# A change to a kernel

A Trainium2 kernel in raw Bass for eight cores. Each change is traced through the code before it is run; then its result is given, and at the end why.

## The inputs

From the reference program:

~~~python
D_MODEL = 1024
BATCH = 16
SEQ = 2048
DEPTH = 1
CHUNK = 64
Q_BLOCK = 128
MIX_WIDTH = D_MODEL
LRU_WIDTH = MIX_WIDTH // 2
LRU_BLOCKS = 8
LRU_BLOCK_DIM = LRU_WIDTH // LRU_BLOCKS
LRU_CONV = 4
LRU_C = 8.0
DIFF_WIDTH = MIX_WIDTH - LRU_WIDTH
DIFF_HEADS = 4
DIFF_VDIM = DIFF_WIDTH // DIFF_HEADS
DIFF_QK = DIFF_VDIM // 2
REL_BUCKETS = 32
REL_MAX_DIST = 128
FFN_MULT = 3
D_FF = FFN_MULT * D_MODEL
FFN_CONV = 3
EPS = 1e-6
SUBLN_EPS = 1e-5
NEG_INF = -1e30
IN_COLS = 2 * LRU_WIDTH + 2 * DIFF_WIDTH + DIFF_WIDTH
kernel_name = "hymba_rglru_diffattn_convffn"
def setup_inputs(seed: int = 0) -> dict:
    key = jax.random.key(seed)
    ks = jax.random.split(key, 24)
    f32 = jnp.float32
    nrm = lambda k, shape, sc: jax.random.normal(k, shape, f32) * sc
    a_c = jax.random.uniform(ks[8], (DEPTH, LRU_WIDTH), f32, 0.9, 0.999)
    a = a_c ** (1.0 / LRU_C)
    lru_lambda = jnp.log(a) - jnp.log1p(-a)
    return {
        "x": nrm(ks[0], (BATCH, SEQ, D_MODEL), 1.0),
        "norm1_g": 1.0 + nrm(ks[1], (DEPTH, D_MODEL), 0.02),
        "w_in": nrm(ks[2], (DEPTH, D_MODEL, IN_COLS), D_MODEL ** -0.5),
        "lru_conv_w": nrm(ks[3], (DEPTH, LRU_CONV, LRU_WIDTH), LRU_CONV ** -0.5),
        "lru_conv_b": nrm(ks[4], (DEPTH, LRU_WIDTH), 0.01),
        "lru_wa": nrm(ks[5], (DEPTH, LRU_BLOCKS, LRU_BLOCK_DIM, LRU_BLOCK_DIM), LRU_BLOCK_DIM ** -0.5),
        "lru_ba": nrm(ks[6], (DEPTH, LRU_BLOCKS, LRU_BLOCK_DIM), 0.01),
        "lru_wx": nrm(ks[7], (DEPTH, LRU_BLOCKS, LRU_BLOCK_DIM, LRU_BLOCK_DIM), LRU_BLOCK_DIM ** -0.5),
        "lru_bx": nrm(ks[9], (DEPTH, LRU_BLOCKS, LRU_BLOCK_DIM), 0.01),
        "lru_lambda": lru_lambda,
        "diff_lq1": nrm(ks[10], (DEPTH, DIFF_QK), 0.1),
        "diff_lk1": nrm(ks[11], (DEPTH, DIFF_QK), 0.1),
        "diff_lq2": nrm(ks[12], (DEPTH, DIFF_QK), 0.1),
        "diff_lk2": nrm(ks[13], (DEPTH, DIFF_QK), 0.1),
        "diff_subln_g": 1.0 + nrm(ks[14], (DEPTH, DIFF_VDIM), 0.02),
        "rel_bias": nrm(ks[15], (REL_BUCKETS, DIFF_HEADS), 0.5),
        "w_out": nrm(ks[16], (DEPTH, MIX_WIDTH, D_MODEL), MIX_WIDTH ** -0.5),
        "norm2_g": 1.0 + nrm(ks[17], (DEPTH, D_MODEL), 0.02),
        "ffn_w_up": nrm(ks[18], (DEPTH, D_MODEL, 2 * D_FF), D_MODEL ** -0.5),
        "ffn_conv_w": nrm(ks[19], (DEPTH, FFN_CONV, D_FF), FFN_CONV ** -0.5),
        "ffn_conv_b": nrm(ks[20], (DEPTH, D_FF), 0.01),
        "ffn_w_down": nrm(ks[21], (DEPTH, D_FF, D_MODEL), D_FF ** -0.5),
        "final_norm_g": 1.0 + nrm(ks[22], (D_MODEL,), 0.02),
    }
~~~

## The kernel

This version passes the check below. Parts that the changes do not touch are left out, as marked.

~~~python
import itertools
import math
from contextlib import ExitStack
import numpy as np
import concourse.bass as bass
import concourse.mybir as mybir
from concourse.bass_utils import run_bass_kernel_spmd
F32 = mybir.dt.float32
BF16 = mybir.dt.bfloat16
AF = mybir.ActivationFunctionType
ALU = mybir.AluOpType
AX = mybir.AxisListType
NCORES = 8
D = 1024
G = 512
NT = 4
# ... lines 17 to 21 left out
def act_us(n, src="ps", ptr=0, acc=False):
    return (0.051 if src == "ps" else 0.093) + n / 1200.0 + 0.093 * ptr + (0.12 if acc else 0.0)
def dve_us(n, fast=1, ptr=0, acc=False):
    return 0.068 + n / 960.0 / fast + 0.06 * ptr + (0.1 if acc else 0.0)
class Buf:
    __slots__ = ("name", "w", "r", "ew", "er")
    def __init__(self, name=""):
        self.name = name
        self.w = None
        self.r = []
        self.ew = None
        self.er = {}
class Pool_:
    def __init__(self, name, n, psum=False):
        self.name = name
        self.n = n
        self.psum = psum
        self.bufs = [Buf("%s%d" % (name, i)) for i in range(n)]
# ... lines 40 to 46 stand in the diff
        self.cls = cls
        self.slots = None
        self.users = set()
        self.left = 0
        self.w = None
        self.r = []
        self.done = 0.0
    @property
    def s(self):
        return self.slots[0]
class Node:
    __slots__ = ("i", "alts", "fn", "reads", "writes", "preds", "succs", "npred", "pri", "tab", "vts", "dma",
                 "fin", "eng", "ready", "tag", "opens", "visit", "stg", "soft")
class Sched:
    NDS = 32
    def __init__(self, nc, stack):
        self.nc = nc
        self.eng = {"pe": nc.tensor, "act": nc.scalar, "dve": nc.vector, "pool": nc.gpsimd, "sp": nc.sync}
# ... lines 65 to 72 left out
        self.dpool = {"sp": list(range(0, 24)), "pool": list(range(24, 32))}
        self.dnext = {"sp": 0, "pool": 0}
        self.waited = {k: {} for k in self.eng}
        self.nodes = []
        self.pri = 0
    def node(self, alts, fn, reads=(), writes=(), tab=None, dma=0, pri=None, tag="", after=(), behind=(), visit=None, soft=()):
# ... lines 79 to 82 left out
        n.reads = list(reads)
        n.writes = list(writes)
# ... lines 85 to 87 left out
        n.dma = dma
        n.pri = self.pri if pri is None else pri
# ... lines 90 to 93 left out
        n.stg = ""
        n.soft = set()
        n.preds.update(m.i for m in behind)
# ... lines 97 to 116 left out
        n.soft = {m.i for m in soft} - n.preds
# ... lines 118 to 126 left out
    def op(self, eng, cost, fn, reads=(), writes=(), **kw):
        return self.node({eng: cost}, fn, reads, writes, **kw)
    def schedule(self, policy):
# ... lines 130 to 137 left out
        free = {e: 0.0 for e in engs}
# ... lines 139 to 141 left out
        left = {}
# ... lines 143 to 173 left out
        while placed < len(nodes):
            best = None
            for e in engs:
# ... lines 177 to 181 left out
                for n in av:
# ... lines 183 to 187 left out
                    sl = []
# ... lines 189 to 202 left out
                    if e == "act" and n.tab is not None and n.tab != cur_tab:
                        tt = t + (6.0 if left.get(cur_visit, 0) else 1.4)
                    key = (tt, n.pri, n.i)
                    if cb is None or key < cb[0]:
                        cb = (key, n, sl, t)
                if cb is not None and (best is None or cb[0] < best[0]):
                    best = (cb[0], cb[1], cb[2], cb[3], e)
            if best is None:
                held = {v for n in nodes if n.fin is None for v in n.vts if v.slots}
                said = ["%s%s held for %s" % (v.pool.name, v.slots, [
                    (i, nodes[i].stg, nodes[i].tag, [(p, nodes[p].stg, nodes[p].tag) for p in nodes[i].preds
                                                     if nodes[p].fin is None], [o.pool.name for o in nodes[i].opens])
                    for i in sorted(v.users) if nodes[i].fin is None][:2]) for v in held]
                raise RuntimeError("no node can be placed:\n" + "\n".join(sorted(said)))
            _, n, sl, t, e = best
            n.eng = e
            hold = n.alts[e]
            if e == "act" and n.tab is not None:
                if n.tab != cur_tab:
                    hold += 1.4
                cur_tab = n.tab
                if n.visit is not None:
                    cur_visit = n.visit
                    left[n.visit] -= 1
# ... lines 227 to 233 stand in the diff
            for v, s in sl:
                v.slots = s
                for j in s:
                    v.pool.owner[j] = v
            for v in n.vts:
                v.left -= 1
                v.done = max(v.done, n.fin)
                if v.left == 0:
                    for j in v.slots:
                        v.pool.owner[j] = None
                        v.pool.free_at[j] = v.done + SEM
            for a in n.alts:
                avail[a].remove(n)
            for s in n.succs:
                m = nodes[s]
                m.npred -= 1
                r = free[e] - slack.get(e, 0.0) if e == "pe" and "pe" in m.alts else n.fin + SEM
                if r > m.ready and n.i not in m.soft:
                    m.ready = r
                if m.npred == 0:
                    if m.tag == "qk":
                        attn[1] += 1
                    for a in m.alts:
                        avail[a].append(m)
            if n.tag == "qk":
                attn[1] -= 1
                attn[2] += 1
            elif n.tag == "pv":
# ... lines 262 to 268 left out
    def _deps(self, eng, reads, writes):
# ... lines 270 to 282 left out
        for s, v in need.items():
            if eng == "pe" and s == ("e", "pe"):
                continue
            if self.waited[eng].get(s, 0) >= v:
# ... lines 287 to 290 left out
    def _emit_node(self, n):
        reads, writes = [], []
# ... lines 293 to 304 left out
        if n.dma:
            pool_ = self.dpool[eng]
# ... lines 307 to 310 left out
            if prev and self.waited[eng].get(s, 0) < prev:
                self.waited[eng][s] = prev
                waits.append((s, prev))
            self.dcount[i] += 16
            tok = (s, self.dcount[i])
            self.prog[eng].append((n.fn, waits, s, 16))
        else:
            self.ecount[eng] += 1
            tok = (("e", eng), self.ecount[eng])
            self.prog[eng].append((n.fn, waits, tok[0], 1))
# ... lines 321 to 327 left out
    def wait_all_dma(self, eng):
        waits = [(("d", i), c) for i, c in enumerate(self.dcount) if c]
        self.prog[eng].append((None, waits, None, 0))
# ... lines 331 to 367 left out
def pack_params(inp):
# ... lines 369 to 385 left out
    kk = np.arange(128)[:, None]
# ... lines 387 to 417 left out
def build(nseq, S, pk_off, npar, nsmall, st_off, nst):
    NG = S // G
    NKT = S // 128
# ... lines 421 to 428 left out
    stg_d = nc.dram_tensor("stage", [128, nst], F32, kind="ExternalInput").ap()
    out_d = nc.dram_tensor("out", [ntok, D], F32, kind="ExternalOutput").ap()
    SLAB, NSLAB = _slab_table()
    x1_d = nc.dram_tensor("x1", [ntok, D], F32).ap()
    wsl_d = nc.dram_tensor("wslab", [NSLAB, 128, 2048], BF16).ap()
    NRA, NRF, NPT, NXR = 4, 4, 3, 5
    with ExitStack() as st:
        S_ = Sched(nc, st)
        T = lambda name, shape, dt: st.enter_context(nc.sbuf_tensor(name, shape, dt))
        prm = T("prm", [128, npar], F32)
        ringA = T("ringA", [128, NRA, 2048], BF16)
        ringF = T("ringF", [128, NRF, 2048], BF16)
        KT = T("KT", [128, max(NG, 4), 4, G], BF16)
        Va = T("Va", [128, max(NKT, 16), 4, 130], BF16)
        xr = T("xr", [128, NXR, 1024], F32)
        xf = T("xf", [128, NT, 1024], F32)
        hb = T("hb", [128, 2, 1024], BF16)
        hT = T("hT", [128, 8, G], BF16)
        hT2 = T("hT2", [128, 8, G], BF16)
        qT = T("qT", [128, 4, G], BF16)
        mixT = T("mixT", [128, 8, G], BF16)
        aT = T("aT", [128, 24, G], BF16)
        gg = T("gg", [128, 4, G], BF16)
# ... lines 452 to 454 left out
        xc = T("xc", [128, 2, G], F32)
        xcb = T("xcb", [128, G], BF16)
        thr = T("thr", [128, G], F32)
        thi = T("thi", [128, G], F32)
        la2 = T("la2", [128, G], F32)
        lhalo = T("lhalo", [128, 4, 3], F32)
        lstate = T("lstate", [128, 4], F32)
        PT = T("PT", [128, NPT, 2, G], BF16)
        acp = T("acp", [128, 8, 129], F32)
        ob = T("ob", [128, 2, NT, 128], BF16)
        facc = T("facc", [128, 3, G], F32)
        raw = T("raw", [128, 3, G + 3], F32)
        fhalo = T("fhalo", [128, 24, 2], F32)
# ... lines 468 to 474 stand in the diff
        P_xr = Pool_("xr", NXR)
        P_xf = Pool_("xf", NT)
        P_fa = Pool_("facc", 3)
# ... lines 478 to 484 stand in the diff
        stg_vt = VT(P_xf, n=2)
        def sv(name):
            o, n = st_off[name]
            return xf[:, stg_vt.s:stg_vt.s + 2, :].rearrange("p a b -> p (a b)")[:, o:o + n]
# ... lines 489 to 491 left out
        def smalloc(name, n):
# ... lines 493 to 495 left out
            b_sm[name] = Buf(name)
# ... lines 497 to 503 left out
        for kind in ("n1", "n2", "nf"):
            for par in range(2):
                for t in range(NT):
# ... lines 507 to 513 stand in the diff
        b_stage = [stg_vt, b_stg2]
        b_hT = [Buf() for t in range(NT)]
        b_hT2 = [Buf() for t in range(NT)]
        b_acp = Buf()
        b_qT = [Buf() for h in range(4)]
        b_KT = [[Buf() for g in range(NG)] for h in range(4)]
        b_V = [Buf() for j in range(NKT)]
        b_mix = [Buf() for k in range(8)]
        b_aT = [Buf() for k in range(24)]
        b_gg = [Buf() for c in range(4)]
        b_bdw = Buf()
        b_ident = Buf()
        b_xcb, b_thr, b_thi, b_la2 = [Buf() for n in range(4)]
        b_lhalo, b_lcorr, b_ltmp, b_ltok = Buf(), Buf(), Buf(), Buf()
        b_lhaloc = [Buf() for c in range(4)]
        b_lstate = [Buf() for c in range(4)]
        b_fhalo = [Buf() for k in range(24)]
        b_fcorr, b_ftmp = Buf(), Buf()
        op = S_.op
        node = S_.node
        bank = lambda v: psum[:, v.s, :]
        S_.pri = 0
        ngrp = nseq * NG
        groups = [(sq, g) for sq in range(nseq) for g in range(NG)]
        def x_rows(gi, t):
            seq, g = groups[gi]
            r0 = seq * S + g * G + t * 128
            return slice(r0, r0 + 128)
        def load_x(src_d, gi, t, tile, pool_, reads=(), **kw):
            v = VT(pool_)
            v.ld = node({"sp": 0.1}, lambda e: e.dma_start(out=tile[:, v.s, :], in_=src_d[x_rows(gi, t), :]), reads=list(reads),
                     writes=[v], dma=524288, tag="ldx", **kw)
            return v
        node({"sp": 0.1}, lambda e: e.dma_start(out=prm[:, 0:nsmall], in_=par_d[:, 0:nsmall]), writes=[b_prm],
             dma=nsmall * 512, tag="prm", pri=-9)
# ... lines 549 to 551 left out
        node({"sp": 0.1}, lambda e: e.dma_start(out=stg_v()[:, 0:128], in_=stg_d[:, 0:128]), writes=[stg_vt, idn],
             dma=128 * 512, tag="stg", pri=-8.5)
        node({"sp": 0.1}, lambda e: e.dma_start(out=stg_v()[:, 128:nst], in_=stg_d[:, 128:nst]), reads=[stg_vt],
             writes=[b_stg2], dma=(nst - 128) * 512, tag="stg", pri=-4.99)
        node({"sp": 0.1}, lambda e: e.dma_start(out=prm[:, nsmall:npar], in_=par_d[:, nsmall:npar]), writes=[b_prmb],
             dma=(npar - nsmall) * 512, tag="prm", pri=-4.5)
# ... lines 558 to 578 left out
        op("act", 0.2, lambda e: e.activation(out=smv("tmp4"), in_=pv("llam"), func=AF.Exp, scale=-1.0),
           reads=[b_prm], writes=[b_sm["tmp4"]], tab="E")
        op("act", 0.2, lambda e: e.activation(out=smv("tmp4"), in_=smv("tmp4"), func=AF.Ln, bias=1.0, scale=1.0),
           reads=[b_sm["tmp4"]], writes=[b_sm["tmp4"]], tab="E")
        for nm, src, f, rb in (("cneg", smv("tmp4"), -8.0, "tmp4"), ("c2neg", smv("tmp4"), -16.0, "tmp4"),
                               ("nba", pv("lba"), -1.0, None), ("nbx", pv("lbx"), -1.0, None),
                               ("subg2", pv("subg"), 1.0 - LAMBDA_INIT, None)):
            op("dve", 0.15, lambda e, nm=nm, src=src, f=f: e.tensor_scalar(out=smv(nm), in0=src, scalar1=f, scalar2=None,
                                                                           op0=ALU.mult),
               reads=[b_sm[rb] if rb else b_prm], writes=[b_sm[nm]])
        op("dve", 1.2, lambda e: e.tensor_tensor(
            out=pv("biasT").rearrange("p (h q) -> p h q", h=4), in0=pv("biasT").rearrange("p (h q) -> p h q", h=4),
# ... lines 591 to 646 stand in the diff
            def sq(e):
                xs = xr[:, v.s, :]
                if e is nc.scalar:
                    return e.activation(out=hb[:, h.s, :], in_=xs, func=AF.Square, scale=1.0 / 32.0,
# ... lines 651 to 653 left out
            node({"act": act_us(1024, "sb", acc=True), "dve": dve_us(1024, acc=True)}, sq, reads=[v],
                 writes=[h, b_sm[ssn]], tag="sq")
            rstd(ssn, rsn, 1, EPS)
            def nrm(e):
                xs = xr[:, v.s, :]
                if e is nc.scalar:
                    return e.activation(out=hb[:, h.s, :], in_=xs, func=AF.Identity, scale=smv(rsn))
                return e.tensor_scalar(out=hb[:, h.s, :], in0=xs, scalar1=smv(rsn), scalar2=None, op0=ALU.mult)
            node({"act": act_us(1024, "sb", ptr=1), "dve": dve_us(1024, fast=2, ptr=1)}, nrm,
                 reads=[v, b_sm[rsn]], writes=[h], tag="nrm")
            p = VT(P_ps)
            def tr(e):
                pbf = bank(p).bitcast(BF16)
# ... lines 667 to 673 stand in the diff
               reads=[p, b_prm], writes=[b_dst[t]], tag="trE")
        def rstd(ssn, rsn, n, eps):
            op("dve", 0.15, lambda e: e.tensor_scalar(out=smv(ssn, 0, n), in0=smv(ssn, 0, n), scalar1=eps, scalar2=None,
                                                      op0=ALU.add),
# ... lines 678 to 681 left out
        MMC = 8 * 0.216
        def mm_fm(slabs, cc, src, b_src, after=(), behind=()):
            p = VT(P_ps)
            def part(hf):
                def f(e):
                    w = slabs[hf][1]()
                    for kk in range(4):
                        last = e.matmul(bank(p), lhsT=w[:, kk, cc * 128:(cc + 1) * 128], rhs=src[:, hf * 4 + kk, :],
                                        start=(hf == 0 and kk == 0), stop=(hf == 1 and kk == 3))
# ... lines 691 to 697 stand in the diff
            p = VT(P_ps)
            def part(hf):
                def f(e):
                    w = slabs[hf][1]()
                    for kk in range(4):
                        last = e.matmul(bank(p), lhsT=src[:, k0 + hf * 4 + kk, t * 128:(t + 1) * 128], rhs=w[:, kk, :],
                                        start=(hf == 0 and kk == 0), stop=(hf == 1 and kk == 3))
# ... lines 705 to 714 stand in the diff
                    return e.activation(out=dst, in_=s(), func=AF.Copy, scale=1.0 if scale is None else scale)
# ... lines 716 to 722 stand in the diff
                v = x0[t] if gi == 0 else load_x(x_d, gi, t, xr, P_xr, after=[b_hT[t]] if gi > 1 else [])
                norm_tile("n1", xi, t, v, hT, b_hT, "g1T")
# ... lines 725 to 748 stand in the diff
               soft=[p.pe])
            def f(e):
                o = raw[:, r_.s, 3:3 + G]
                return e.activation(out=o, in_=bank(p), func=AF.Copy) if e is nc.scalar else e.tensor_copy(out=o, in_=bank(p))
            node({"act": act_us(512), "dve": dve_us(512)}, f, reads=[p], writes=[r_], tag="raw")
            node(HALO, lambda e: e.tensor_copy(out=halo, in_=raw[:, r_.s, 3 + G - n:3 + G]), reads=[r_], writes=[b_halo],
               tag="halo")
            return r_
        def conv(r_, n, tile, v, w_ap, b_ap, out, b_out):
            def first(e):
                o, i = tile[:, v.s, :], raw[:, r_.s, 3:3 + G]
                if e is nc.scalar:
                    return e.activation(out=o, in_=i, func=AF.Identity, scale=w_ap[:, n:n + 1], bias=b_ap)
                return e.tensor_scalar(out=o, in0=i, scalar1=w_ap[:, n:n + 1], scalar2=b_ap, op0=ALU.mult, op1=ALU.add)
            node(CONV1, first, reads=[r_, b_prm], writes=[v], tag="conv")
            for k in range(n - 1, -1, -1):
                last = k == 0 and out is not None
                nd = op("dve", dve_us(512, ptr=1), lambda e, k=k, last=last: e.scalar_tensor_tensor(
                    out=out if last else tile[:, v.s, :], in0=raw[:, r_.s, 3 - n + k:3 - n + k + G], scalar=w_ap[:, k:k + 1],
# ... lines 768 to 770 left out
        CONV1 = {"pool": 1.1, "dve": dve_us(512, fast=2, ptr=2), "act": act_us(512, "sb", ptr=2)}
        HALO = {"pool": 0.35, "dve": 0.13}
        def stage_L(gi):
            seq, g = groups[gi]
            first = (g == 0)
            pr = S_.pri
# ... lines 777 to 783 stand in the diff
                w_ap = lw[:, c, :]
                r_ = conv_in(p, 3, lhalo[:, c, :], b_lhaloc[c])
                x_ = VT(P_xc)
                ends.append(conv(r_, 3, xc, x_, w_ap, pv("lcb", c, c + 1), None, None))
                op("pool", 0.8, lambda e, x_=x_: e.tensor_copy(out=xcb[:], in_=xc[:, x_.s, :]), reads=[x_],
                   writes=[b_xcb])
                pr_, pi_ = VT(P_ps), VT(P_ps)
                op("pe", 0.25, lambda e, c=c, pr_=pr_: e.matmul(bank(pr_), lhsT=bdw[:, 0, c, :], rhs=xcb[:], start=True,
                                                               stop=True), reads=[b_bdw, b_xcb], writes=[pr_, b_ltok])
                gate = [op("pe", 0.25, lambda e, c=c, pi_=pi_: e.matmul(bank(pi_), lhsT=bdw[:, 1, c, :], rhs=xcb[:], start=True,
                                                               stop=True), reads=[b_bdw, b_xcb, b_ltok], writes=[pi_])]
                def A(dst, b_dst, src, b_src, func, cost, **kw):
                    extra = kw.pop("extra", [])
                    op("act", cost, lambda e: e.activation(out=dst, in_=src() if callable(src) else src, func=func, **kw),
                       reads=b_src + extra, writes=[b_dst], tab="E", tag="lru")
                s1 = act_us(512, "sb")
                sp_ = act_us(512, "sb", ptr=1)
                A(thr[:], b_thr, lambda pr_=pr_: bank(pr_), [pr_], AF.Exp, act_us(512, ptr=1), scale=-1.0,
                  bias=smv("nba", c, c + 1), extra=[b_sm["nba"]])
                A(thi[:], b_thi, lambda pi_=pi_: bank(pi_), [pi_], AF.Exp, act_us(512, ptr=1), scale=-1.0,
                  bias=smv("nbx", c, c + 1), extra=[b_sm["nbx"]])
                A(thr[:], b_thr, thr[:], [b_thr], AF.Ln, s1, bias=1.0, scale=1.0)
                A(thi[:], b_thi, thi[:], [b_thi], AF.Ln, s1, bias=1.0, scale=1.0)
                A(thr[:], b_thr, thr[:], [b_thr], AF.Exp, s1, scale=-1.0)
                A(la2[:], b_la2, thr[:], [b_thr], AF.Exp, sp_, scale=smv("c2neg", c, c + 1), extra=[b_sm["c2neg"]])
                A(thr[:], b_thr, thr[:], [b_thr], AF.Exp, sp_, scale=smv("cneg", c, c + 1), extra=[b_sm["cneg"]])
                A(la2[:], b_la2, la2[:], [b_la2], AF.Ln, s1, bias=1.0, scale=-1.0)
                op("dve", dve_us(512), lambda e: e.scalar_tensor_tensor(out=thi[:], in0=la2[:], scalar=0.5, in1=thi[:],
                                                                        op0=ALU.mult, op1=ALU.subtract),
                   reads=[b_la2], writes=[b_thi], tag="lru")
                A(thi[:], b_thi, thi[:], [b_thi], AF.Exp, s1)
                op("dve", dve_us(512), lambda e, x_=x_: e.tensor_tensor(out=thi[:], in0=thi[:], in1=xc[:, x_.s, :],
# ... lines 816 to 820 left out
                   reads=[b_thr, b_thi, b_lstate[c], b_ltok], writes=[b_la2], tag="lru")
                op("dve", 0.12, lambda e, c=c: e.tensor_copy(out=lstate[:, c:c + 1], in_=la2[:, G - 1:G]),
                   reads=[b_la2], writes=[b_lstate[c]], tag="lru")
                op("pool", 1.2, lambda e, c=c: e.tensor_tensor(out=mixT[:, c, :], in0=gg[:, c, :], in1=la2[:], op=ALU.mult),
# ... lines 825 to 831 stand in the diff
                                                                        func=AF.Gelu_apprx_tanh),
                   reads=[p], writes=[b_gg[c]], tab="G", tag="gg", visit=visit)
        def stage_B(gi):
            seq, g = groups[gi]
            nj = g * NT + NT
            pr0 = S_.pri
            for h in range(4):
                S_.pri = pr0 + h
                acc = [VT(P_ps, cls="acc") for _ in range(3)]
                region = lambda il, c: ((c * 4 + il) // 3, ((c * 4 + il) % 3) * 130, c * 4 + il)
                for j in range(nj):
                    i0 = max(0, j - g * NT)
                    N = (NT - i0) * 128
                    gk = j // NT
                    s = VT(P_ps, n=2, cls="qk")
                    def qk(e, s=s, j=j, N=N, h=h, i0=i0):
                        for c in range(2):
# ... lines 849 to 855 stand in the diff
                    boff, wn = 0, 0
                    if d0 == 0:
                        boff, wn = 0, (256 if i0 < NT - 1 else 128)
                    elif d0 == 1:
                        boff, wn = 128, 128
                    if wn:
                        bias_ap = pv("biasT", h * 256 + boff, h * 256 + boff + wn)
                        op("dve", dve_us(2 * wn), lambda e, s=s, wn=wn, bias_ap=bias_ap: e.tensor_tensor(
# ... lines 864 to 866 left out
                    pt = VT(P_pt)
                    op("act", act_us(2 * N, ptr=1), lambda e, s=s, pt=pt, N=N, h=h: e.activation(
                        out=PT[:, pt.s, :, 0:N], in_=psum[:, s.s:s.s + 2, 0:N], func=AF.Exp,
                        bias=pv("farb", h, h + 1)),
                       reads=[s, b_prm], writes=[pt], tab="E", tag="exp")
                    def pvm(e, pt=pt, i0=i0, h=h, j=j, acc=acc):
                        for c in range(2):
                            for il in range(i0, NT):
                                ab, off, rr = region(il, c)
                                last = e.matmul(psum[:, acc[ab].s, off:off + 129],
                                                lhsT=PT[:, pt.s, c, (il - i0) * 128:(il - i0 + 1) * 128],
# ... lines 878 to 884 stand in the diff
                D_ = lambda cost, fn, reads, writes: op("dve", cost, fn, reads=reads, writes=writes, tag="an")
                D_(0.15, lambda e: e.reciprocal(out=smv("rs").rearrange("p (r o) -> p r o", o=1), in_=acp[:, :, 128:129]),
                   [b_acp], [b_sm["rs"]])
                D_(0.15, lambda e: e.tensor_scalar(out=smv("rs2n"), in0=smv("rs", 4, 8), scalar1=smv("neglam"),
# ... lines 889 to 892 left out
                bc = lambda ap: ap.unsqueeze(2).to_broadcast([128, NT, 128])
                D_(dve_us(512), lambda e: e.tensor_tensor(out=O1, in0=O1, in1=bc(smv("rs", 0, 4)), op=ALU.mult),
                   [b_sm["rs"]], [b_acp])
                D_(dve_us(512), lambda e: e.tensor_tensor(out=O2, in0=O2, in1=bc(smv("rs2n")), op=ALU.mult),
                   [b_sm["rs2n"]], [b_acp])
                D_(dve_us(512), lambda e: e.tensor_tensor(out=O1, in0=O1, in1=O2, op=ALU.add), [], [b_acp])
                D_(dve_us(512), lambda e: e.scalar_tensor_tensor(out=O2, in0=O1, scalar=1.0 / 128.0, in1=O1, op0=ALU.mult,
                                                                 op1=ALU.mult), [], [b_acp])
                D_(dve_us(512), lambda e: e.tensor_reduce(out=smv("sso"), in_=O2, axis=AX.X, op=ALU.add),
                   [b_acp], [b_sm["sso"]])
                rstd("sso", "rstdo", NT, SUBLN_EPS)
                o = VT(P_ob)
                D_(dve_us(512), lambda e, o=o: e.tensor_tensor(out=ob[:, o.s, :, :], in0=O1, in1=bc(smv("rstdo")),
                                                               op=ALU.mult),
                   [b_acp, b_sm["rstdo"]], [o])
                p = VT(P_ps)
                def tr(e, o=o, p=p):
                    pbf = bank(p).bitcast(BF16)
# ... lines 911 to 917 stand in the diff
                        return e.activation(out=mixT[:, 4 + h, :], in_=src, func=AF.Identity, scale=smv("subg2"))
                    return e.tensor_scalar(out=mixT[:, 4 + h, :], in0=src, scalar1=smv("subg2"), scalar2=None, op0=ALU.mult)
                node({"act": act_us(512, ptr=1), "dve": dve_us(512, ptr=1)}, ev, reads=[p, b_sm["subg2"]],
                     writes=[b_mix[4 + h]], tag="trE")
            S_.pri = pr0
            return [first_qk]
# ... lines 924 to 930 stand in the diff
                for c2 in range(2):
                    p = mm_tm(sl[c2], t, mixT, b_mix, soft=[v.ld])
                    def add(e, c2=c2, v=v, p=p):
                        xs = xr[:, v.s, c2 * 512:(c2 + 1) * 512]
                        return e.tensor_tensor(out=xs, in0=bank(p), in1=xs, op=ALU.add)
                    op("dve", dve_us(512), add, reads=[p], writes=[v], tag="res")
                node({"sp": 0.1}, lambda e, v=v, t=t: e.dma_start(out=x1_d[x_rows(gi, t), :], in_=xr[:, v.s, :]), reads=[v],
                     writes=[b_x1[gi][t]], dma=524288, tag="stx")
                norm_tile("n2", xi, t, v, hT2, b_hT2, "g2T")
        def stage_F1(gi):
            seq, g = groups[gi]
            xi = gi % 2
            tok0 = seq * S + g * G
            first = (g == 0)
            pr = S_.pri
            fw = pv("fcw").rearrange("p (c k) -> p c k", c=24)
            if first:
                op("pool", 0.6, lambda e: e.memset(fhalo[:], 0.0), writes=b_fhalo)
            cur = None
# ... lines 950 to 956 stand in the diff
                a_ = VT(P_fa)
                n = conv(r_, 2, facc, a_, fw[:, fc, :], pv("fcb", fc, fc + 1), aT[:, fc, :], b_aT[fc])
                convs.append(n)
            return units, convs
        def stage_F2(gi, convs, visit):
            pr = S_.pri
            for k in range(6):
                op("act", act_us(2048, "sb"), lambda e, k=k: e.activation(
                    out=aT[:, 4 * k:4 * k + 4, :], in_=aT[:, 4 * k:4 * k + 4, :], func=AF.Gelu_apprx_tanh),
                   reads=[], writes=b_aT[4 * k:4 * k + 4], tab="G", tag="gelu", behind=[convs[19]] if gi + 1 < ngrp else [],
# ... lines 967 to 973 stand in the diff
                   reads=[p], writes=[b_aT[fc]], tag="val")
        def stage_F3(gi, gates):
            pr = S_.pri
# ... lines 977 to 983 stand in the diff
                            xs = xf[:, v.s, c2 * 512:(c2 + 1) * 512]
                            return e.tensor_tensor(out=xs, in0=bank(p), in1=xs, op=ALU.add)
                        op("dve", dve_us(512), add, reads=[p], writes=[vx[t]], tag="res")
            for t in range(NT):
                v = vx[t]
                ssn, rsn = "ssnf%d%d" % (gi % 2, t), "rsnf%d%d" % (gi % 2, t)
                h = VT(P_hb)
                def sq(e, h=h, v=v, ssn=ssn):
                    if e is nc.scalar:
                        return e.activation(out=hb[:, h.s, :], in_=xf[:, v.s, :], func=AF.Square, scale=1.0 / 32.0,
# ... lines 994 to 996 left out
                node({"act": act_us(1024, "sb", acc=True), "dve": dve_us(1024, acc=True)}, sq, reads=[v],
                     writes=[h, b_sm[ssn]], tag="fin")
                rstd(ssn, rsn, 1, EPS)
                op("dve", dve_us(1024, ptr=1), lambda e, v=v, rsn=rsn: e.scalar_tensor_tensor(
                    out=xf[:, v.s, :], in0=xf[:, v.s, :], scalar=smv(rsn), in1=pv("gfb"), op0=ALU.mult, op1=ALU.mult),
                   reads=[b_sm[rsn], b_prmb], writes=[v], tag="fin")
                node({"sp": 0.1}, lambda e, v=v, t=t: e.dma_start(out=out_d[x_rows(gi, t), :], in_=xf[:, v.s, :]), reads=[v],
# ... lines 1004 to 1009 stand in the diff
            cum = 0.0
            for n in ns:
                n.stg = "%s%d" % (f.__name__[6:], args[0])
                n.pri = period + f0 + (f1 - f0) * cum / tot
                cum += n.alts.get("pe", 0.0)
            return out
        FR = dict(N=(-0.22, -0.18), A=(-0.18, -0.05), F1=(0.0, 0.33), G=(0.335, 0.34), F2=(0.34, 0.67), F3=(0.67, 1.0),
                  L=(0.42, 0.6), B=(-0.06, 0.55), C=(0.68, 0.9))
        paced(-6, 0, 1, stage_N, 0)
        paced(-5, 0, 0.3, stage_G, 0, (), "g")
        paced(-5, 0.1, 0.4, stage_L, 0)
        paced(-5, 0.4, 1, stage_A, 0)
        bq = paced(-4, 0, 1, stage_B, 0)
        if ngrp > 1:
            paced(-2, 0, 0.1, stage_N, 1)
            paced(-2, 0.1, 1, stage_A, 1)
        paced(-3, 0, 1, stage_C, 0, bq)
        for gi in range(ngrp):
            nxt = gi + 1 < ngrp
            units, convs = paced(gi, *FR["F1"], stage_F1, gi)
            if nxt:
                paced(gi, *FR["G"], stage_G, gi + 1, [units[21]], gi)
            paced(gi, *FR["F2"], stage_F2, gi, convs, gi)
            paced(gi, *FR["F3"], stage_F3, gi, units)
            if nxt:
                e = 0.1 if gi + 2 == ngrp else 0.0
                e2 = 0.1 if gi + 3 == ngrp else 0.0
                paced(gi - e, *FR["L"], stage_L, gi + 1)
                bq = paced(gi - e, *FR["B"], stage_B, gi + 1)
                if gi + 2 < ngrp:
                    paced(gi + 1 - e2, *FR["N"], stage_N, gi + 2)
                    paced(gi + 1 - e2, *FR["A"], stage_A, gi + 2)
                paced(gi - e, *FR["C"], stage_C, gi + 1, bq)
# ... lines 1043 to 1049 stand in the diff
                return (2, 3, 4)
            if attn[1] == 0 and attn[2] == 0:
                return (5, 6, 7, 4, 3, 2, 1, 0)
            return (5, 6, 7)
        S_.schedule({"attn": attn, "slots": slots,
                     "slack": {"pe": 0.15}})
        S_.wait_all_dma("sp")
# ... lines 1057 to 1061 left out
def _run(inputs, nseq, S, ncores):
    pk, stp = pack_params(inputs)
    params = pk.build()
    stage = stp.build()
    key = (nseq, S)
    if key not in _CACHE:
        _CACHE[key] = build(nseq, S, pk.off, pk.n, pk.small, stp.off, stp.n)
    nc = _CACHE[key]
# ... lines 1070 to 1076 left out
    for c in range(ncores):
        xs = x[c * nseq:(c + 1) * nseq].reshape(nseq * S, D)
        in_maps.append({"x": np.ascontiguousarray(xs), "w_in": w_in, "w_out": w_out, "w_up": w_up, "w_down": w_dn,
# ... lines 1080 to 1083 left out
def kernel(**inputs):
    x = inputs["x"]
    B, S, _ = x.shape
    nseq = B // NCORES
    return _run(inputs, nseq, S, NCORES)
~~~

## The check

Each version is built for the chip and then run in the instruction-level simulator with its race detector on. The run must end, and the outputs must be finite and agree with the reference within bounds. A version can fail by a data race, a semaphore race, a deadlock, NaN or inf, wrong values, a read of memory that it has not written, or a refusal by the build. The simulator fills memory that was never written with NaN and refuses most reads of bytes that still belong to an earlier tile. The race detector takes semaphore waits and drains, with what follows from them, as order. Queue order serves between TensorE's matmuls and transposes, except in the row-tile case below; on another engine it does not order a compute instruction's write after an earlier compute instruction's read, whatever the distance. It also counts as data races, when nothing orders them, two engines on one PSUM bank and 32-partition quadrant, reads included; two matmuls from different row tiles of one tiling mode into one bank and quadrant; and two Pool instructions in which different Q7 cores both read or both write the same 16 partitions, the cores being counted from each operand's start partition. A wait on an engine's compute instruction covers its earlier compute instructions. Most reads of SBUF or PSUM bytes last written under another tensor's name are refused, padding included.

## Change 1, to the kernel above

~~~diff
--- before.py
+++ after.py
@@ -40,7 +40,7 @@
         self.free_at = [0.0] * n
         self.owner = [None] * n
 class VT:
-    __slots__ = ("pool", "n", "cls", "slots", "users", "left", "w", "r", "done", "pe", "ld")
+    __slots__ = ("pool", "n", "cls", "slots", "users", "left", "w", "r", "done", "pe", "ld", "early")
     def __init__(self, pool, n=1, cls=None):
         self.pool = pool
         self.n = n
@@ -227,7 +227,7 @@
             if n.dma:
                 dma_free = max(dma_free, t + 0.6) + n.dma / bw
                 n.fin = dma_free + 1.6
-                free[e] = t + 0.07
+                free[e] = t + (hold if e == "pool" else 0.07)
             else:
                 free[e] = t + hold
                 n.fin = t + hold + TAIL[e]
@@ -468,7 +468,7 @@
         psum = st.enter_context(nc.psum_tensor("pb", [128, 8, 512], F32))
         block = st.enter_context(nc.Block())
         P_ps = Pool_("ps", 8, psum=True)
-        P_A = Pool_("ringA", NRA)
+        P_A = Pool_("ringA", NRA + 4)
         P_F = Pool_("ringF", NRF)
         P_hb = Pool_("hb", 2)
         P_pt = Pool_("PT", NPT)
@@ -478,7 +478,6 @@
         P_raw = Pool_("raw", 3)
         P_xc = Pool_("xc", 2)
         P_ob = Pool_("ob", 2)
-        P_st = Pool_("stage", 4)
         def pv(name, a=0, b=None):
             o, n = pk_off[name]
             return prm[:, o + a:o + (n if b is None else b)]
@@ -507,7 +506,6 @@
                     smalloc("ss%s%d%d" % (kind, par, t), 1)
                     smalloc("rs%s%d%d" % (kind, par, t), 1)
         b_prm, b_prmb = Buf("prm"), Buf("prmb")
-        b_stg, b_stg1 = Buf("stage"), Buf("stage1")
         b_slabd = [Buf() for i in range(NSLAB)]
         b_x1 = [[Buf() for t in range(NT)] for g in range(nseq * NG)]
         b_stg2 = Buf()
@@ -591,56 +589,43 @@
             in1=pv("farb").unsqueeze(2).to_broadcast([128, 4, 256]), op=ALU.subtract),
            reads=[b_prm], writes=[b_prmb])
         chain = {}
+        now = [0]
         uses, casts = {}, {}
-        kst = lambda i: KT[:, i, :, :].rearrange("p b c -> p (b c)").bitcast(F32)
-        vst = lambda j: Va[:, j:j + 4, :, :].rearrange("p a b c -> p (a b c)")[:, 0:2048].bitcast(F32)
-        stg_ap = {P_st: [kst(2), vst(8), kst(3), vst(12)],
-                  P_fa: [facc[:, i:i + 2, :].rearrange("p a b -> p (a b)") for i in range(2)],
-                  P_raw: [raw[:, i:i + 2, :].rearrange("p a b -> p (a b)")[:, 0:1024] for i in range(2)]}
+        slabA = [ringA[:, i, :] for i in range(NRA)] + [KT[:, i, :, :].rearrange("p b c -> p (b c)") for i in (2, 3)] + [
+            Va[:, j:j + 4, :, :].rearrange("p a b c -> p (a b c)")[:, 0:2048] for j in (8, 12)]
+        b_early = Buf("early")
         xfb = xf[:, :, :].rearrange("p a b -> p (a b)").bitcast(BF16).rearrange("p (a b) -> p a b", a=NT)
-        dn_stage = itertools.cycle([(P_st, 1), (P_fa, 2), (P_st, 1), (P_raw, 2)])
         def w_src(key):
             nm, s, hf = key
             wd = {"in": win_d, "out": wout_d, "up": wup_d, "dn": wdn_d}[nm]
             c, r0 = (divmod(s, 3)[0], divmod(s, 3)[1] * 1024) if nm == "dn" else (s, 0)
             r0 += hf * 512
             return wd[r0:r0 + 512, c * 512:(c + 1) * 512].rearrange("(kk p) c -> p kk c", p=128)
+        ringA_ = lambda i: slabA[i]
+        ringF_ = lambda i: ringF[:, i, :]
         def load_slab(key, pool_, ring, pri):
             si = SLAB[key]
-            v = VT(pool_)
+            v = VT(pool_, cls="early" if pool_ is P_A and now[0] < 2 else None)
+            v.early = [b_early] if v.cls else []
             line = "A" if pool_ is P_A else "F"
             fifo = chain.get(line, ())
             uses[key] = uses.get(key, 0) + 1
             late = key[0] in ("up",) and key[2] == 1 and ngrp > 2
             if uses[key] <= (2 if late else 1):
-                st_, sn = P_st, 1
-                b_st = b_stg if uses[key] == 1 and key[0] != "dn" else b_stg1
                 src = w_src(key)
-                for q in range(2):
-                    if key[0] == "dn":
-                        st_, sn = next(dn_stage)
-                    g = VT(st_, n=sn, cls="hi" if b_st is b_stg1 else None)
-                    node({"sp": 0.1}, lambda e, g=g, q=q, st_=st_: e.dma_start(
-                        out=stg_ap[st_][g.s].rearrange("p (kk c) -> p kk c", kk=2), in_=src[:, 2 * q:2 * q + 2, :]),
-                        reads=[b_st], writes=[g], dma=524288, pri=pri, tag="ldw", soft=casts.get(line, [])[-4:-3])
-                    def cast(e, g=g, q=q, st_=st_):
-                        o = ring[:, v.s, q * 1024:(q + 1) * 1024]
-                        if e is nc.scalar:
-                            return e.activation(out=o, in_=stg_ap[st_][g.s], func=AF.Copy)
-                        return e.tensor_copy(out=o, in_=stg_ap[st_][g.s])
-                    n = node({"dve": dve_us(1024, fast=2), "act": act_us(1024, "sb"), "pool": 1.1}, cast, reads=[g, b_st],
-                             writes=[v], pri=pri, tag="cast", soft=fifo)
-                    fifo = (n,)
-                    casts.setdefault(line, []).append(n)
+                n = node({"pool": 1.0}, lambda e: e.dma_start(
+                    out=ring(v.s).rearrange("p (kk c) -> p kk c", kk=4), in_=src), writes=[v], dma=1048576, pri=pri,
+                    tag="ldw", soft=list(fifo) + casts.get(line, [])[-2:-1])
+                casts.setdefault(line, []).append(n)
                 if uses[key] == (2 if late else 1):
-                    node({"sp": 0.1}, lambda e: e.dma_start(out=wsl_d[si], in_=ring[:, v.s, :]), reads=[v],
+                    node({"sp": 0.1}, lambda e: e.dma_start(out=wsl_d[si], in_=ring(v.s)), reads=[v],
                          writes=[b_slabd[si]], dma=524288, pri=pri, tag="wb")
             else:
-                n = node({"sp": 0.1}, lambda e: e.dma_start(out=ring[:, v.s, :], in_=wsl_d[si]), reads=[b_slabd[si]],
+                n = node({"sp": 0.1}, lambda e: e.dma_start(out=ring(v.s), in_=wsl_d[si]), reads=[b_slabd[si]],
                          writes=[v], dma=524288, pri=pri, tag="ld", soft=fifo)
             chain[line] = (n,)
             v.ld = n
-            return v, lambda: ring[:, v.s, :].rearrange("p (kk c) -> p kk c", kk=4)
+            return v, lambda: ring(v.s).rearrange("p (kk c) -> p kk c", kk=4)
         def norm_tile(kind, xi, t, v, dst, b_dst, gname):
             ssn, rsn = "ss%s%d%d" % (kind, xi, t), "rs%s%d%d" % (kind, xi, t)
             h = VT(P_hb)
@@ -667,7 +652,7 @@
                 for k in range(8):
                     last = e.transpose(pbf[:, k * 128:(k + 1) * 128], hb[:, h.s, k * 128:(k + 1) * 128], ident[:])
                 return last
-            op("pe", 0.65, tr, reads=[h, b_ident], writes=[p], tag="tr", after=[b_dst[t]])
+            op("pe", 0.5, tr, reads=[h, b_ident], writes=[p], tag="tr", after=[b_dst[t]])
             op("dve", dve_us(1024), lambda e: e.tensor_tensor(
                 out=dst[:, :, t * 128:(t + 1) * 128], in0=bank(p).bitcast(BF16).rearrange("p (k q) -> p k q", k=8),
                 in1=pv(gname).unsqueeze(2).to_broadcast([128, 8, 128]), op=ALU.mult),
@@ -691,7 +676,7 @@
                     return last
                 return f
             for hf in range(2):
-                p.pe = op("pe", MMC / 2, part(hf), reads=[slabs[hf][0]] + b_src, writes=[p], tag="mm",
+                p.pe = op("pe", MMC / 2, part(hf), reads=[slabs[hf][0]] + slabs[hf][0].early + b_src, writes=[p], tag="mm",
                           after=after if hf == 0 else (), behind=behind if hf == 0 else (), soft=[slabs[1][0].ld])
             return p
         def mm_tm(slabs, t, src, b_src, after=(), k0=0, tag="mm", soft=()):
@@ -705,10 +690,10 @@
                     return last
                 return f
             for hf in range(2):
-                op("pe", MMC / 2, part(hf), reads=[slabs[hf][0]] + b_src, writes=[p], tag=tag,
+                op("pe", MMC / 2, part(hf), reads=[slabs[hf][0]] + slabs[hf][0].early + b_src, writes=[p], tag=tag,
                    after=after if hf == 0 else (), soft=list(soft) + [slabs[1][0].ld])
             return p
-        def evac(p, dst, b_dst, scale=None, n=512, src=None, stg=()):
+        def evac(p, dst, b_dst, scale=None, n=512, src=None):
             s = (lambda: bank(p)) if src is None else src
             def f(e):
                 if e is nc.scalar:
@@ -716,7 +701,7 @@
                 if scale is None:
                     return e.tensor_copy(out=dst, in_=s())
                 return e.tensor_scalar(out=dst, in0=s(), scalar1=scale, scalar2=None, op0=ALU.mult)
-            node({"act": act_us(n), "dve": dve_us(n)}, f, reads=[p] + list(stg), writes=[b_dst], tag="ev")
+            node({"act": act_us(n), "dve": dve_us(n)}, f, reads=[p], writes=[b_dst], tag="ev")
         def stage_N(gi):
             xi = gi % 2
             for t in range(NT):
@@ -725,24 +710,22 @@
         def stage_A(gi):
             seq, g = groups[gi]
             pr = S_.pri
-            if gi == 2 or ngrp == 2 and gi == 1:
-                op("pool", 0.6, lambda e: e.memset(Va[:, 8:12, :, 128:130], 1.0), writes=[b_stg] + b_V[8:12])
-            if gi == 3:
-                op("pool", 0.6, lambda e: e.memset(Va[:, 12:16, :, 128:130], 1.0), writes=[b_stg1] + b_V[12:16])
-            stg = {2: [b_stg], 3: [b_stg1]}.get(gi, [])
-            sl = [load_slab(("in", 2, hf), P_A, ringA, pr) for hf in range(2)]
+            if gi == 2:
+                op("pool", 0.6, lambda e: e.memset(Va[:, 8:16, :, 128:130], 1.0),
+                   writes=[b_early] + b_V[8:16] + [b_KT[h][k] for h in range(4) for k in (2, 3)])
+            sl = [load_slab(("in", 2, hf), P_A, ringA_, pr) for hf in range(2)]
             for h in range(4):
-                p = mm_fm(sl, h, hT, b_hT, after=[b_qT[h]] + stg)
-                evac(p, qT[:, h, :], b_qT[h], scale=0.125, stg=stg)
-            sl = [load_slab(("in", 3, hf), P_A, ringA, pr) for hf in range(2)]
+                p = mm_fm(sl, h, hT, b_hT, after=[b_qT[h]])
+                evac(p, qT[:, h, :], b_qT[h], scale=0.125)
+            sl = [load_slab(("in", 3, hf), P_A, ringA_, pr) for hf in range(2)]
             for h in range(4):
-                p = mm_fm(sl, h, hT, b_hT, after=[b_KT[h][g]] + stg)
-                evac(p, KT[:, g, h, :], b_KT[h][g], stg=stg)
-            sl = [load_slab(("in", 4, hf), P_A, ringA, pr) for hf in range(2)]
+                p = mm_fm(sl, h, hT, b_hT, after=[b_KT[h][g]])
+                evac(p, KT[:, g, h, :], b_KT[h][g])
+            sl = [load_slab(("in", 4, hf), P_A, ringA_, pr) for hf in range(2)]
             for t in range(NT):
                 jt = g * NT + t
-                p = mm_tm(sl, t, hT, [b_hT[t]], after=[b_V[jt]] + stg)
-                evac(p, Va[:, jt, :, 0:128], b_V[jt], src=lambda p=p: bank(p).rearrange("p (h e) -> p h e", h=4), stg=stg)
+                p = mm_tm(sl, t, hT, [b_hT[t]], after=[b_V[jt]])
+                evac(p, Va[:, jt, :, 0:128], b_V[jt], src=lambda p=p: bank(p).rearrange("p (h e) -> p h e", h=4))
         def conv_in(p, n, halo, b_halo):
             r_ = VT(P_raw)
             node(HALO, lambda e: e.tensor_copy(out=raw[:, r_.s, 3 - n:3], in_=halo), reads=[b_halo], writes=[r_], tag="halo",
@@ -777,7 +760,7 @@
             lw = pv("lcw").rearrange("p (c k) -> p c k", c=4)
             if first:
                 op("pool", 0.6, lambda e: e.memset(lhalo[:], 0.0), writes=b_lhaloc)
-            sl = [load_slab(("in", 0, hf), P_A, ringA, pr) for hf in range(2)]
+            sl = [load_slab(("in", 0, hf), P_A, ringA_, pr) for hf in range(2)]
             gate, ends = [], []
             for c in range(4):
                 p = mm_fm(sl, c, hT, b_hT, behind=([ends[0]] if c == 3 else []) if gi == 0 else gate)
@@ -825,7 +808,7 @@
                    reads=[b_gg[c], b_la2], writes=[b_mix[c]], tag="lru")
         def stage_G(gi, behind=(), visit=None):
             pr = S_.pri
-            sl = [load_slab(("in", 1, hf), P_A, ringA, pr) for hf in range(2)]
+            sl = [load_slab(("in", 1, hf), P_A, ringA_, pr) for hf in range(2)]
             for c in range(4):
                 p = mm_fm(sl, c, hT, b_hT, after=[b_gg[c]], behind=behind)
                 op("act", act_us(512), lambda e, p=p, c=c: e.activation(out=gg[:, c, :], in_=bank(p),
@@ -849,7 +832,7 @@
                             last = e.matmul(psum[:, s.s + c, 0:N], lhsT=KT[c * 64:(c + 1) * 64, j // NT, h, (j % NT) * 128:(j % NT + 1) * 128],
                                             rhs=qT[c * 64:(c + 1) * 64, h, i0 * 128:G], start=True, stop=True)
                         return last
-                    nq = op("pe", 0.06 + N / 2400.0, qk, reads=[b_KT[h][gk], b_qT[h]], writes=[s], tag="qk")
+                    nq = op("pe", 0.204 + N / 2400.0, qk, reads=[b_KT[h][gk], b_qT[h]], writes=[s], tag="qk")
                     if h == 3 and j == 0:
                         first_qk = nq
                     d0 = g * NT + i0 - j
@@ -878,7 +861,7 @@
                                                 rhs=Va[:, j, h, 0:129], start=(j == 0 and rr % 3 == 0),
                                                 stop=(j == g * NT + il), skip_group_check=True)
                         return last
-                    op("pe", 2 * (NT - i0) * 0.085, pvm, reads=[pt, b_V[j]], writes=acc, tag="pv")
+                    op("pe", 2 * (NT - i0) * 0.0575 + 0.01, pvm, reads=[pt, b_V[j]], writes=acc, tag="pv")
                 for ab, r0, nr in ((0, 0, 3), (1, 3, 3), (2, 6, 2)):
                     evac(acc[ab], acp[:, r0:r0 + nr, :], b_acp, n=nr * 129,
                          src=lambda v=acc[ab], nr=nr: bank(v)[:, 0:nr * 130].rearrange("p (r w) -> p r w", w=130)[:, :, 0:129])
@@ -911,7 +894,7 @@
                     for il in range(NT):
                         last = e.transpose(pbf[:, il * 128:(il + 1) * 128], ob[:, o.s, il, :], ident[:])
                     return last
-                op("pe", 0.33, tr, reads=[o, b_ident], writes=[p], tag="tr", after=[b_mix[4 + h]])
+                op("pe", 0.26, tr, reads=[o, b_ident], writes=[p], tag="tr", after=[b_mix[4 + h]])
                 def ev(e, p=p, h=h):
                     src = bank(p).bitcast(BF16)[:, 0:G]
                     if e is nc.scalar:
@@ -924,7 +907,7 @@
         def stage_C(gi, behind=()):
             xi = gi % 2
             pr = S_.pri
-            home = (P_xf, xfb) if gi == 0 else (P_A, ringA)
+            home = (P_xf, lambda i: xfb[:, i, :]) if gi == 0 else (P_A, ringA_)
             sl = [[load_slab(("out", c2, hf), *home, pr) for hf in range(2)] for c2 in range(2)]
             for t in range(NT):
                 v = load_x(x_d, gi, t, xr, P_xr, behind=behind)
@@ -950,7 +933,7 @@
             units, convs = [], []
             for fc in range(24):
                 if fc % 4 == 0:
-                    cur = [load_slab(("up", fc // 4, hf), P_F, ringF, pr) for hf in range(2)]
+                    cur = [load_slab(("up", fc // 4, hf), P_F, ringF_, pr) for hf in range(2)]
                 p = mm_fm(cur, fc % 4, hT2, b_hT2, after=[b_aT[fc]])
                 units.append(p.pe)
                 r_ = conv_in(p, 2, fhalo[:, fc, :], b_fhalo[fc])
@@ -967,7 +950,7 @@
                    visit=visit)
             for fc in range(24):
                 if fc % 4 == 0:
-                    cur = [load_slab(("up", 6 + fc // 4, hf), P_F, ringF, pr) for hf in range(2)]
+                    cur = [load_slab(("up", 6 + fc // 4, hf), P_F, ringF_, pr) for hf in range(2)]
                 p = mm_fm(cur, fc % 4, hT2, b_hT2, after=[b_aT[fc]])
                 op("dve", dve_us(512), lambda e, p=p, fc=fc: e.tensor_tensor(out=aT[:, fc, :], in0=bank(p), in1=aT[:, fc, :],
                                                                              op=ALU.mult),
@@ -977,7 +960,7 @@
             vx = [load_x(x1_d, gi, t, xf, P_xf, reads=[b_x1[gi][t]], soft=gates[-1:]) for t in range(NT)]
             for c2 in range(2):
                 for ks in range(3):
-                    sl = [load_slab(("dn", c2 * 3 + ks, hf), P_F, ringF, pr) for hf in range(2)]
+                    sl = [load_slab(("dn", c2 * 3 + ks, hf), P_F, ringF_, pr) for hf in range(2)]
                     for t in range(NT):
                         p = mm_tm(sl, t, aT, b_aT[ks * 8:ks * 8 + 8], k0=ks * 8, tag="dn", soft=[vx[t].ld])
                         def add(e, c2=c2, v=vx[t], p=p):
@@ -1004,6 +987,7 @@
                      dma=524288, tag="st")
         def paced(period, f0, f1, f, *args):
             i0 = len(S_.nodes)
+            now[0] = args[0]
             out = f(*args)
             ns = S_.nodes[i0:]
             tot = sum(n.alts["pe"] for n in ns if "pe" in n.alts) or 1.0
@@ -1043,7 +1027,7 @@
         attn = [0, 0, 0]
         def slots(v, p):
             if not p.psum:
-                return (2, 3) if v.cls == "hi" and p is P_st else range(p.n)
+                return range(p.n) if p is not P_A or v.cls else range(NRA)
             if v.cls == "qk":
                 return (0,)
             if v.cls == "acc":
~~~

### Trace

1. Hunks in order.
- `VT` gains the attribute `early`.
- The scheduler charges a Pool DMA its `hold` instead of 0.07.
- `P_A` grows from 4 slots to 8. `P_st`, `b_stg` and `b_stg1` go.
- New names are `now`, `slabA`, `b_early`, `ringA_` and `ringF_`. `load_slab` turns fp32-to-bf16 staging plus cast into one Pool DMA. The write-back and reload take `ring(v.s)`.
- The costs of `tr`, `qk` and `pv` change.
- `mm_fm` and `mm_tm` read `slabs[hf][0].early`. `evac` loses `stg`.
- `stage_A` has one memset, at gi 2, writing `b_early`, `b_V[8:16]` and the `b_KT` entries of groups 2 and 3.
- Stages G, L, C, F1, F2 and F3 pass ring functions. `home` becomes a lambda on `xfb`.
- `paced` sets `now[0] = args[0]`. `slots` gives a `P_A` tile all 8 slots if it has a class, else 0 to 3.

2. Shapes of the slab homes. `KT[:, i, :, :]` is 4*512 = 2048 bf16, a full slab. `Va[:, j:j+4, :, :]` is 4*4*130 = 2080, cut to 2048. Slots 4, 5, 6, 7 are KT group 2, KT group 3, Va tiles 8 to 11 and Va tiles 12 to 15. `T("KT", [128, max(NG, 4), 4, G])` with NG = 4 and Va with 16 tiles hold them. Nothing is out of bounds, and SBUF does not grow.

3. Is the casting DMA legal? `n = node({"pool": 1.0}, lambda e: e.dma_start(...in_=src), ...)` goes from fp32 DRAM to bf16 SBUF on Pool. The Trainium skill's DMA page allows a cast only on the GpSimd path, and this is that path. The destination is split `(kk c)` with kk = 4 and c = 512, and the source is `(kk p) c -> p kk c` over 512 rows, so both sides are [128, 4, 512]. Rows of 512 are contiguous on both sides, and partitions are dim 0. It closes. Tokens come from `self.dpool[eng]`, where Pool owns semaphores 24 to 31, each guarded by `if prev and self.waited...`, so no semaphore has two DMAs in flight.

4. Stage C of group 0 uses `P_xf` with `xfb[:, i, :]`, a bf16 view with a 2048-element row per slot. `v.cls` is None because the pool is not `P_A`, and `v.early = []`. `stg_vt` owns two `P_xf` slots through the same pool, so the owner table separates them. Nothing is wrong here.

5. The essential question is who orders a slab in slots 4 to 7 against K and V written there under `b_KT` and `b_V`. A load has `writes=[v]` only; it neither reads nor writes `b_early`. The matmuls read `b_early`. The memset writes `b_early`, so it follows every reader of `b_early` created before it. The scheme therefore holds only if every early tile is created before `stage_A(2)`.

6. Run the creation order with nseq = 2, NG = 4 and ngrp = 8. The prologue is N0, G0, L0, A0, B0, N1, A1, C0. Trip gi = 0 is F1(0), G(1), F2(0), F3(0), L(1), B(1), then `if gi + 2 < ngrp` N(2) and A(2), then `paced(gi - e, *FR["C"], stage_C, gi + 1, bq)`, that is C(1). So C(1) is created after A(2).

7. Which class do C(1)'s slabs get? `paced` sets `now[0] = args[0]`, which is 1. `home` for gi = 1 is `(P_A, ringA_)`. The class is `"early" if pool_ is P_A and now[0] < 2`, so all four "out" slabs of C(1) are early and may take slots 4 to 7. In trip gi = 1, C(2) has `now[0]` = 2 and is confined to 0 to 3. Only C(1) falls outside the scheme. Prologue tiles, G(1), L(1) and A(1) are created before the memset and are covered.

8. What orders C(1)'s load against the memset and the evacuations of A(2)? Its `uses[key]` is 2 for "out", not late, so it is the `sp` node with `reads=[b_slabd[si]]`, `writes=[v]` and `soft=fifo`. The fifo edge comes from line "A", whose last entry is A(2)'s second `("in", 4, 1)` load. No edge names `b_early`, `b_KT` or `b_V`. C(1)'s matmuls do read `b_early` and so follow the memset, but they come after the load and do not hold it back.

9. Would the load really pick a high slot? A(2) has six slabs with `cls` None, in slots 0 to 3. The `soft` chain still counts in `npred` (the loop decrements it for every successor and skips only the ready time), so C(1)'s loads are placed after all six. When the last V slab is placed, the two q slabs have been replaced and slots 0 to 3 hold two K slabs and two V slabs. Slots 4 to 7 were last held by work of G(1), L(1) or A(1) and are free. SP is charged 0.07, and the key is `(tt, n.pri, n.i)` with earliest time first, so a load that fits now goes now. The choosing lines 189 to 202 are left out, but a free slot among 4 to 7 is offered while the low ones are owned. Four loads could well fill KT group 2, KT group 3 and both Va blocks.

10. Follow one: the first "out" slab to slot 4, `KT[:, 2, :, :]`. A(2) at g = 2 runs `evac(p, KT[:, g, h, :], b_KT[h][g])` for h = 0 to 3 on ACT or DVE, into the same bytes. Through slot 4 the load waits only for the slot's former writer and readers. It waited indirectly for q matmuls, because the V slab loads ahead of it on SP reused the q slots, but those matmuls precede the K evacuations. Nothing orders the DMA write with the K evacuation. Later B(2) `qk` reads `KT[..., 2, h, ...]` under `b_KT` while C(1)'s matmul reads the same bytes as weights. Neither direction has an edge.

11. A slab in slot 6 or 7 meets `memset(Va[:, 8:16, :, 128:130], 1.0)`: most of those columns lie inside the first 2048 elements of a block. The memset's waits are for earlier `b_early` readers and do not include this load. A second unordered pair results, and the V evacuations add more.

12. Does the wait of C(1)'s matmuls on the memset create a deadlock? The memset needs matmuls of the prologue, G(1) and L(1), none of which needs C(1). A(2) needs N(2), whose inputs come from `x_d` and whose `hT` reuse waits for L(1). No cycle appears in the printed lines.

13. Other places. The V ones columns of tiles 8 to 15 are written once, at gi 2; gi 6 and 7 evacuate only `0:128`, so the ones survive. A(3) writes KT group 3 after the same memset through `b_KT[h][3]`. Changed costs reorder ready work and can move it to another engine or slot. The DRAM write-back and reload are tied by `b_slabd[si]`.

14. Weighing. The fault met first is the C(1) load into KT or Va bytes, unordered with A(2)'s evacuations and memset. It depends on the hidden slot choice, but A(2) occupying all four low slots points to it. Wrong values would come of the same overlap, yet the detector should report the unordered pair first. The forecast is a data race, with a pass only if the scheduler happens to keep C(1) in slots 0 to 3.

Verdict before the run: it fails with a data race (chance of passing: 14 in 100).

### Result

The version failed with a data race.

~~~text
RaceCondition: Single-core race (core 0)
WRITE(KT) without proper synchronization with prior op WRITE(KT) that updates d15 to 64, but this WRITE only waited on d15 >= 48. The prior op is SDMA packets on HWDGE queue of SP (qSPDynamicHW) engines 0,1,2,3,4,5,6,7,8,9,10,11,12,13,14,15 (#87 on engine 0).
Prior Instruction I-20916 :  SP DMACopy out=[dt.bfloat16@KT_set+4096:[[8192, 128], [1, 2048]]] in=[dt.bfloat16@wslab_set+2621440:[[2048, 128], [1, 2048]]] queue=qSPDynamicHW mode=Copy oob_is_err=True cce_op=AluOpType.bypass single_packet=False ant_dge_precooked=True  update:S[d15]+=16
Current Instruction I-12216 : ACT Activation out=[dt.bfloat16@KT_set+4096:[[8192, 128], [1, 512]]] in=[dt.float32@pb_set+2560:[[4096, 128], [1, 512]], 0, 1, 0] func=ActivationFunctionType.Copy  update:S[s_act]++1
~~~

## Trying a fix

Steps 6 to 10 found it: the copy I-20916 (d15 to 64) puts wslab block 10, likely C(1)'s first "out" slab, in KT+4096, group 2; evacuation I-12216 waited only for 48. A repair must keep C(1), created after the memset, out of the early class.

~~~diff
--- before.py
+++ after.py
@@ -606,5 +606,5 @@
         def load_slab(key, pool_, ring, pri):
             si = SLAB[key]
-            v = VT(pool_, cls="early" if pool_ is P_A and now[0] < 2 else None)
+            v = VT(pool_, cls="early" if pool_ is P_A and now[0] < 2 and key[0] != "out" else None)
             v.early = [b_early] if v.cls else []
             line = "A" if pool_ is P_A else "F"
~~~

C(1) then uses slots 0 to 3, like C(2). Every remaining early tile is created before A(2), so its matmuls precede the memset. Early write-backs are covered through group 1's reloads of the same "in" slabs, whose matmuls read `b_early`. Four "out" slabs exactly fill the low slots, and the fifo lets A(2) go first, as in later groups; a placement stall or a hidden second fault remains the smaller risk. Chance of passing: 82 in 100.

The patched version passed the check.

The run confirms that keeping C(1)'s "out" slabs out of the early class removes the pair, with no stall and no second fault reported; the patched version was not run on a chip. The patch cures the fault. It gives up the four added slots for that stage alone, so its loads must wait for slots 0 to 3. The printed lines show no other P_A tile to mend. That block 10 is an "out" slab rests on left-out lines, as "likely" says; the patch changes the class of no tile but C(1)'s four, and its pass bears this out. "Must" was too strong: by the printed code, creating C(1) before A(2) would also put its matmuls ahead of the memset, though that was not run.

## Why change 1 failed

The deciding rule, from the code, is that dependencies follow creation order and `Buf` or `VT`, not bytes. Before change 1, P_A had only its four ring slots, and staging in KT and Va was tied by `b_stg` and `b_stg1`. A chip could be harmed: with no order between them, K can overwrite weights still to be read, or weights can overwrite K. The Trainium skill's DMA page gives a kernel author only the completion semaphore as proof that data landed.

The trace in hindsight. Steps 6 to 10 decided it, and they hold: creation order, the class of C(1)'s slabs, the missing edge, and slot 4 against the K evacuation.

Step 9 rested on left-out lines: that soft edges count in `npred`, and which slot is picked. The message settles that a `wslab` reload took KT group 2 with no order against the evacuation. The Va clashes of step 11 share this cause; no message shows them, and the patched version rules them out by the same condition.

Step 13 ties write-back and reload through `b_slabd` but leaves the write-back's read of KT or Va bytes against the later memset. The forecast closes that: group 1 reloads the same "in" slabs, and its matmuls read `b_early` before the memset.

To carry over. When a pool gains slots that alias another tensor and one write of a guard buffer closes them, list in creation order every tile allowed into those slots; any created after that write is not covered by it, whatever its group number, and needs an order of its own. One created before is covered only where each access reads the guard or is ordered before one that does.
